# A change to a kernel

A Trainium2 kernel in Tile for eight cores. Each change is traced through the code before it is run; then its result is given, and at the end why.

## The inputs

From the reference program:

~~~python
D_MODEL = 1024
BATCH = 1
SEQ = 512
DEPTH = 2
N_BRANCH = 4
BRANCH_W = 256
SGU_GROUPS = 4
SGU_GD = BRANCH_W // SGU_GROUPS
SGU_CHUNK = 128
ATT_HEADS = 4
ATT_HD = 64
IDX_HEADS = 8
IDX_HD = 64
TOPK_MAX = 256
QBLOCK = 128
ROPE_THETA = 10000.0
MLSTM_HEADS = 4
MLSTM_HD = 64
MLSTM_CHUNK = 128
CONV_WIDTH = 3
D_FF = 4 * D_MODEL
EPS = 1e-6
SPLIT_SIZES = (
    BRANCH_W, BRANCH_W,
    ATT_HEADS * ATT_HD, ATT_HEADS * ATT_HD, ATT_HEADS * ATT_HD,
    IDX_HEADS * IDX_HD, IDX_HD, IDX_HEADS,
    MLSTM_HEADS * MLSTM_HD, MLSTM_HEADS * MLSTM_HD, MLSTM_HEADS * MLSTM_HD, MLSTM_HEADS * MLSTM_HD,
    MLSTM_HEADS, MLSTM_HEADS,
    BRANCH_W, BRANCH_W, BRANCH_W,
    N_BRANCH * D_MODEL,
)
IN_W = sum(SPLIT_SIZES)
kernel_name = "hybrid_gated_parallel_mixers"
_drawn_inputs = setup_float32
def setup_float32(seed: int = 0) -> dict:
    key = jax.random.key(0)
    ks = jax.random.split(key, 20)
    f32 = jnp.float32
    def nrm(k, shape, scale):
        return jax.random.normal(k, shape, f32) * scale
    def gain(k, shape):
        return 1.0 + 0.02 * jax.random.normal(k, shape, f32)
    f_bias = jnp.linspace(3.0, 6.0, MLSTM_HEADS, dtype=f32)[None, :] + 0.1 * jax.random.normal(ks[11], (DEPTH, MLSTM_HEADS), f32)
    return {
        "x": nrm(ks[0], (BATCH, SEQ, D_MODEL), 1.0),
        "ln_mix": gain(ks[1], (DEPTH, D_MODEL)),
        "w_in": nrm(ks[2], (DEPTH, D_MODEL, IN_W), D_MODEL ** -0.5),
        "sgu_norm": gain(ks[3], (DEPTH, BRANCH_W)),
        "sgu_w": nrm(ks[4], (DEPTH, SGU_GROUPS, SGU_CHUNK, SGU_CHUNK), SGU_CHUNK ** -0.5),
        "sgu_b": gain(ks[5], (DEPTH, SGU_GROUPS, SGU_CHUNK)),
        "q_norm": gain(ks[6], (DEPTH, ATT_HD)),
        "k_norm": gain(ks[7], (DEPTH, ATT_HD)),
        "kidx_norm": gain(ks[8], (DEPTH, IDX_HD)),
        "mlstm_i_bias": nrm(ks[10], (DEPTH, MLSTM_HEADS), 0.1),
        "mlstm_f_bias": f_bias,
        "mlstm_norm": gain(ks[12], (DEPTH, MLSTM_HEADS * MLSTM_HD)),
        "conv_w": nrm(ks[13], (DEPTH, CONV_WIDTH, BRANCH_W), CONV_WIDTH ** -0.5),
        "w_branch": nrm(ks[14], (DEPTH, N_BRANCH, BRANCH_W, D_MODEL), BRANCH_W ** -0.5),
        "w_out": nrm(ks[15], (DEPTH, D_MODEL, D_MODEL), D_MODEL ** -0.5),
        "ln_mlp": gain(ks[16], (DEPTH, D_MODEL)),
        "w_up": nrm(ks[17], (DEPTH, D_MODEL, D_FF), D_MODEL ** -0.5),
        "w_down": nrm(ks[18], (DEPTH, D_FF, D_MODEL), D_FF ** -0.5),
    }
def setup_float32(seed=0):
    import zlib
    import numpy as np
    out = dict(_drawn_inputs(seed))
    spreads = {}
    factors = {'sgu_norm': 8.0,
     'sgu_b': 6.31,
     'q_norm': 8.0,
     'k_norm': 8.0,
     'kidx_norm': 6.444,
     'mlstm_i_bias': 8.0,
     'mlstm_norm': 7.934}
    for name, (base, spread) in spreads.items():
        noise = np.random.default_rng([zlib.crc32(name.encode()), seed]).standard_normal(out[name].shape)
        drawn = base * np.exp(spread * noise) if base else spread * noise
        out[name] = __import__('jax').numpy.asarray(drawn.astype(out[name].dtype))
    for name, factor in factors.items():
        out[name] = (out[name] * factor).astype(out[name].dtype)
    return out
def setup_inputs():
    return {k: jnp.asarray(v).astype(jnp.bfloat16) for k, v in setup_float32(0).items()}
~~~

## The kernel

This version passes the check below. Parts that the changes do not touch are left out, as marked.

~~~python
import numpy as np
import concourse.bass as bass
from concourse import mybir
NC8 = 8
F16 = mybir.dt.float16
BF = mybir.dt.bfloat16
F32 = mybir.dt.float32
I16 = mybir.dt.int16
ACT = mybir.ActivationFunctionType
ALU = mybir.AluOpType
AX = mybir.AxisListType
ALL8 = ("core_a", "core_b", "hbm")
GROUPS = [list(range(8))]
EPS = 1e-6
NEG = -1e30
REPL = -3e38
NBR = 3664
CW = NBR // 8
O_AU, O_AV, O_BQ, O_BK, O_BV, O_QI, O_KI, O_WI = 0, 256, 512, 768, 1024, 1280, 1792, 1856
O_CQ, O_CK, O_CV, O_CO, O_CI, O_CF, O_DB, O_DC, O_DX = 1864, 2120, 2376, 2632, 2888, 2892, 2896, 3152, 3408
def input_shard_spec():
    return {
        "ln_mlp": (None, ALL8),
        "w_branch": (None, None, None, ALL8),
        "w_out": (None, None, ALL8),
        "w_up": (None, None, ALL8),
        "w_down": (None, ALL8, None),
        "sgu_w": (None, None, "hbm", None),
        "sgu_b": (None, None, "hbm"),
    }
def _tables():
# ... lines 32 to 43 left out
    for c in range(8):
# ... lines 45 to 56 left out
        f32[c, :, 306:370] = np.tile(cT, (4, 1))
        f32[c, :, 370:434] = np.tile(np.concatenate([-sT, sT], 0), (2, 1))
        sel = np.zeros((128, 4, 128), np.float32)
        for tt in range(4):
# ... lines 61 to 65 left out
        f16[c, :, 128:256] = np.tile(np.eye(64), (2, 2))
# ... lines 67 to 69 left out
        f16[c, :, 512:576] = np.tile(np.eye(64), (2, 1))
# ... lines 71 to 76 left out
        f16[c, 0:64, 704:832] = np.tile(np.eye(64), (1, 2))
# ... lines 78 to 84 left out
        bias[c, 0:64, 256:512] = np.tile(mb, (1, 4))
        e2 = np.tile(np.eye(64), (1, 2))
# ... lines 87 to 89 left out
def kernel(tc, ins, outs):
    nc = tc.nc
    V, S, G, PE = nc.vector, nc.scalar, nc.gpsimd, nc.tensor
# ... lines 93 to 98 left out
    with contextlib.ExitStack() as st:
        cp = st.enter_context(tc.sbuf_pool(name="const", bufs=1))
        wp = st.enter_context(tc.sbuf_pool(name="wts", bufs=2))
        bp = st.enter_context(tc.sbuf_pool(name="big", bufs=1))
        sp = st.enter_context(tc.sbuf_pool(name="work", bufs=1))
        pb = st.enter_context(tc.psum_pool(name="pbig", bufs=4))
        ps = st.enter_context(tc.psum_pool(name="psml", bufs=4))
        def pbig(shape=(128, 512), dt=F32, name="pbt"):
            return pb.tile(list(shape), dt, name=name, tag="pb")
        def psml(shape, dt=F32, name="pst"):
            return ps.tile(list(shape), dt, name=name, tag="ps")
        pid = nc.sync.partition_id()
        pidv = nc.vector.partition_id()
        idb = cp.tile([128, 128], BF, name="idb")
        idbf = idb[:]
        xf = bp.tile([128, 4, 1024], BF, name="xf", tag="g8", bufs=2)
        lnr = cp.tile([8, 128], BF, name="lnr")
# ... lines 116 to 120 left out
        c32 = cp.tile([128, t32.shape[2]], F32, name="c32")
        c16 = cp.tile([128, t16.shape[2]], F16, name="c16")
        cbf = cp.tile([128, tbf.shape[2]], BF, name="cbf")
# ... lines 124 to 126 left out
        id16, fold16, swap16 = c16[:, 0:128], c16[:, 128:256], c16[:, 256:384]
# ... lines 128 to 135 left out
        onesbf = cp.tile([128, 1], BF, name="onesbf")
        V.memset(onesbf[:], 1.0)
        mhalf = cp.tile([128, 16], F32, name="mhalf")
        G.memset(mhalf[:], -0.5)
        ones128 = cp.tile([128, 128], F16, name="ones128")
        V.memset(ones128[:], 1.0)
        ones128 = ones128[:]
        oh = cp.tile([4, 4, 64], F32, name="oh")
        ones16 = cp.tile([1, 64], BF, name="ones16")
        V.memset(ones16[:], 1.0)
        LW = []
        def alloc_w():
            w = {}
            w["w1"] = wp.tile([128, 8, CW], BF, name="w1", bufs=1)
            w["wq"] = wp.tile([128, 8, 512], BF, name="wq", bufs=1)
            w["wk"] = wp.tile([128, 8, 72], BF, name="wk", bufs=1)
            w["wf"] = wp.tile([128, 8, 8], BF, name="wf")
            w["wg"] = wp.tile([128, 8, 4, 128], BF, name="wg", bufs=1)
            w["wb"] = wp.tile([128, 4, 2, 128], BF, name="wb", bufs=1)
            w["wo"] = wp.tile([128, 8, 128], BF, name="wo", bufs=1)
            w["wu"] = wp.tile([128, 8, 512], BF, name="wu", bufs=1)
            w["wd"] = wp.tile([128, 4, 1024], BF, name="wd", bufs=1)
            w["gx"] = wp.tile([128, 2], BF, name="gx")
            w["gk"] = wp.tile([128, 1], BF, name="gk")
            w["qkg"] = wp.tile([64, 2, 64], BF, name="qkg")
            w["sg"] = wp.tile([64, 256], BF, name="sg", bufs=1)
            w["mn"] = wp.tile([64, 256], BF, name="mn", bufs=1)
            w["cw"] = wp.tile([128, 2, 3], BF, name="cw")
            w["ifb"] = wp.tile([4, 2], BF, name="ifb")
            w["sw"] = wp.tile([64, 4, 128], BF, name="sw", bufs=1)
            w["sbb"] = wp.tile([1, 4, 64], BF, name="sbb")
            return w
        def dep(load, after):
            if after is not None:
                tc.add_manual_dep(load.ins, after.ins.name,
                                  mybir.DependencyInfo(mybir.DependencyClass.Sync, mybir.DependencyReason.DATA))
        def load_tiny(l, after):
            w = LW[l]
            q = nc.sync
            dep(q.dma_start(out=w["ifb"][:, 0:1], in_=ins["mlstm_i_bias"][l].rearrange("(p o) -> p o", o=1)), after)
            dep(q.dma_start(out=w["ifb"][:, 1:2], in_=ins["mlstm_f_bias"][l].rearrange("(p o) -> p o", o=1)), after)
            dep(q.dma_start(out=w["gx"][:, 0:1], in_=ins["ln_mix"][l, bass.ds(pid * 128, 128)].rearrange("(p o) -> p o", o=1)), after)
            dep(q.dma_start(out=w["gx"][:, 1:2], in_=ins["ln_mlp"][l].rearrange("(p o) -> p o", o=1)), after)
# ... lines 179 to 201 left out
        def load_big(l, names, after=None):
# ... lines 203 to 237 left out
            def __init__(self, dsts, sems=None):
                self.cm = tc.collective(replica_groups=GROUPS, shared_outs=dsts, sems=sems or len(dsts))
                self.cc = self.cm.__enter__()
                self.i = 0
            def send(self, dst, src, **kw):
                sem = self.cc.sems[self.i]
                self.i += 1
                inc = self.cc.remote_dma_broadcast_einops(dst, src, remote_sem=sem, **kw)
                self.cc.wait_inc(sem, inc, acquire=[dst])
                return self.cc.last_trigger
            def close(self):
                self.cm.__exit__(None, None, None)
        AG = dict(repeat="R p f -> S p R f")
        def prep0(l):
            w = LW[l]
            gk32 = wp.tile([128, 1], F32, name="gk32")
            G.tensor_scalar(out=gk32[:], in0=w["gk"][:], scalar1=0.125, scalar2=0.0, op0=ALU.mult, op1=ALU.add)
            w["gk32"] = gk32
        def prep0x(l):
            w = LW[l]
            gx32 = wp.tile([128, 3], F32, name="gx32")
            G.tensor_copy(out=gx32[:, 0:2], in_=w["gx"][:])
            G.tensor_scalar(out=gx32[:, 2:3], in0=w["gx"][:, 1:2], scalar1=0.5, scalar2=0.0, op0=ALU.mult, op1=ALU.add)
            w["gx32"] = gx32
            ifb = wp.tile([4, 2], F32, name="ifb32")
            G.tensor_copy(out=ifb[:], in_=w["ifb"][:])
            w["ifb32"] = ifb
        def prep(l):
            w = LW[l]
            wki = wp.tile([128, 8, 128], F16, name="wki", bufs=1)
            wm = wp.tile([128, 8], F32, name="wm", bufs=1)
# ... lines 269 to 276 left out
            wsm = wp.tile([128, 8, 16], BF, name="wsm")
# ... lines 278 to 280 left out
        def prepc(l):
            w = LW[l]
            gk32 = w["gk32"]
            csg = wp.tile([128, 512], F32, name="csg", bufs=1)
            S.activation(out=csg[:], in_=cs16, func=ACT.Copy, scale=gk32[:, 0:1])
            w["csg"] = csg
        def prep2(l):
            w = LW[l]
            cw32 = wp.tile([128, 2, 3], F32, name="cw32")
            G.tensor_copy(out=cw32[:], in_=w["cw"][:])
            w["cw32"] = cw32
            cq = wp.tile([64, 2, 64], F16, name="cq")
            sq = wp.tile([64, 2, 64], F16, name="sq")
# ... lines 294 to 299 left out
        def prepw(l):
            w = LW[l]
            cw32 = w["cw32"]
            cwd = wp.tile([128, 2, 3, 128], F16, name="cwd", bufs=1)
            for a_ in range(2):
                for k_ in range(3):
                    S.activation(out=cwd[:, a_, k_, :], in_=id16, func=ACT.Copy, scale=cw32[:, a_, k_:k_ + 1])
            w["cwd"] = cwd
        def prep2c(l):
            w = LW[l]
            sm = wp.tile([64, 4, 128], F16, name="sm", bufs=1)
            G.tensor_tensor(out=sm[:], in0=w["sw"][:], in1=sgmask.unsqueeze(1).broadcast_to([64, 4, 128]), op=ALU.mult)
            w["sm"] = sm
            mn = wp.tile([64, 256], F32, name="mnh", bufs=1)
            G.tensor_scalar(out=mn[:], in0=w["mn"][:], scalar1=0.5, scalar2=0.0, op0=ALU.mult, op1=ALU.add)
            w["mnh"] = mn
            sb = wp.tile([1, 4, 64], BF, name="sb")
            G.tensor_scalar(out=sb[:], in0=w["sbb"][:], scalar1=0.5, scalar2=0.0, op0=ALU.mult, op1=ALU.add)
            w["sb"] = sb
        def prep2b(l):
            w = LW[l]
            pT = psml([64, 4, 2, 64], F16)
            for g in range(4):
                for h in range(2):
                    PE.transpose(pT[:, g, h, :], w["sm"][:, g, 64 * h:64 * h + 64], id16[0:64, 0:64])
            wT = wp.tile([64, 2, 4, 64], F16, name="wT", bufs=1)
            wtm = wp.tile([64, 4, 64], F16, name="wtm", bufs=1)
            S.activation(out=wT[:, 0], in_=pT[:, :, 0, :], func=ACT.Copy, scale=c32[0:64, 304:305])
            S.activation(out=wtm[:], in_=pT[:, :, 0, :], func=ACT.Copy, scale=c32[0:64, 305:306])
            w["wT"] = wT
            return lambda: V.tensor_tensor(out=wT[:, 1], in0=pT[:, :, 1, :], in1=wtm[:], op=ALU.add)
        def perm(ap, tt):
            return ap[:, 128 * tt:128 * tt + 128]
        def warm(n, pj=None):
            if pj is None:
                pj = psml([128, 512])
            for _ in range(n):
                PE.matmul(pj[:], lhsT=idbf, rhs=cbf[:, 0:512], start=True, stop=True)
            return pj
        def new_x():
            return [bp.tile([128, 8, 256], F16, name="Xh%d" % h) for h in range(2)]
        def new_sta():
            return sp.tile([128, 8, 4], F32, name="sta", bufs=2)
        def new_h(dt, name, **kw):
            return [bp.tile([128, 256], dt, name=name + str(h), **kw) for h in range(2)]
        def send_x(blk, h, X, xg):
            blk.send(X[h][:], xg[h][:], **AG)
        def send_stats(blk, sta, xcur):
            pst = psml([128, 4])
            for h in range(2):
                xq = sp.tile([128, 256], BF, name="xq", bufs=2)
                S.activation(out=xq[:], in_=xcur[h][:], func=ACT.Square)
                for tt in range(2):
                    PE.matmul(pst[:, 2 * h + tt:2 * h + tt + 1], lhsT=perm(xq[:], tt), rhs=onesbf[:], start=True, stop=True)
            sts = sp.tile([128, 4], F32, name="sts", bufs=2)
            V.tensor_copy(out=sts[:], in_=pst[:])
            return blk.send(sta[:], sts[:], **AG)
        def stats(sta, ss=None):
            if ss is None:
                ss = sp.tile([128, 4], F32, name="ss", bufs=2)
                V.tensor_reduce(out=ss[:], in_=sta[:].rearrange("p r t -> p t r"), axis=AX.X, op=ALU.add)
            ms = sp.tile([128, 4], F32, name="ms", bufs=2)
            V.tensor_scalar(out=ms[:], in0=ss[:], scalar1=1.0 / 1024, scalar2=EPS, op0=ALU.mult, op1=ALU.add)
            rs = rsqrt(ms[:], [128, 4], "rs", bufs=2)
            return ms, rs
        def to16(a, shape, name):
            r = sp.tile(shape, F16, name=name, bufs=2)
            V.tensor_copy(out=r[:], in_=a)
            return r
        def mkdiag(vals, n=2):
            dg = sp.tile([128, n, 128], F16, name="dg", bufs=2)
            for tt in range(n):
                V.tensor_scalar(out=dg[:, tt, :], in0=id16, scalar1=vals[:, tt:tt + 1], scalar2=None, op0=ALU.mult)
            return dg
        def rowmm(pr, dg, n=2):
            for tt in range(n):
                PE.matmul(perm(pr, tt), lhsT=ones128, rhs=dg[:, tt, :], start=True, stop=True)
        def rsqrt(ms, shape, name, bufs=1, dt=F32):
            r = sp.tile(shape, dt, name=name, bufs=bufs)
            G.tensor_tensor(out=r[:], in0=ms, in1=mhalf[0:shape[0], 0:shape[1]], op=ALU.pow)
            return r
        ET = mybir.EngineType
        st.enter_context(tc.manual_schedule(engines={ET.PE, ET.DVE, ET.Activation, ET.Pool}))
        M1i = bp.tile([128, 150], I16, name="M1")
        M1 = M1i[:].bitcast(F16)
        R1i = bp.tile([128, 9, 150], I16, name="R1")
        R1 = R1i[:].bitcast(F16)
        R2 = bp.tile([64, 9, 256], F16, name="R2")
        G.memset(R1i[:, 0, :], 0)
        G.memset(R2[:, 0, :], 0.0)
        v1 = bp.tile([64, 4, 65], F16, name="v1")
        G.memset(v1[:], 1.0)
        qbd = bp.tile([128, 2, 2, 64], F16, name="qbd")
        aqbd = bp.tile([128, 2, 2, 64], F16, name="aqbd")
        iqbd = bp.tile([128, 4, 2, 64], F16, name="iqbd")
        cbd = bp.tile([128, 2, 2, 65], F16, name="cbd")
# ... lines 396 to 399 left out
        act0 = cp.tile([128, 1], F32, name="act0")
        S.activation(out=act0[:], in_=onesbf[:], func=ACT.Exp)
        X = new_x()
        ss4 = cp.tile([128, 4], F32, name="ss4")
        xj = bp.tile([128, 4, 512], BF, name="xj", tag="s4")
        def stat0(t):
            S.activation(out=xj[:, 0:2].rearrange("p a b -> p (a b)"), in_=xf[:, t, :], func=ACT.Square, accum_out=ss4[:, t:t + 1])
        pln = psml([128, 8], BF)
        PE.transpose(pln[:], lnr[:], idbf[0:8, 0:8])
        gx8 = cp.tile([128, 8], F32, name="gx8")
        V.tensor_copy(out=gx8[:], in_=pln[:])
# ... lines 411 to 427 left out
        xin = sp.tile([128, 4, 128], BF, name="xin", tag="qkr")
        def own_x():
            px = psml([128, 4, 128], BF)
            for t in range(4):
                PE.transpose(px[:, t, :], xin[:, t, :], idbf)
            for h in range(2):
                S.copy(out=xs[h][:], in_=px[:, 2 * h:2 * h + 2].rearrange("p t c -> p (t c)"))
        for l in range(2):
            w = LW[l]
            Q = bp.tile([64, NBR], F16, name="Q")
            Qr = Q[:].rearrange("p (r f) -> p r f", r=8)
            Vr = bp.tile([128, 4, 256], F16, name="Vr")
            kTa = bp.tile([128, 8, 128], F16, name="kTa")
            YA = bp.tile([128, 8, 384], F16, name="YA", tag="g8", bufs=2)
            YBA = bp.tile([128, 8, 128], F16, name="YBA")
            ba = Block([Qr, Vr[:], R1i[:, 1:9, :], kTa[:], R2[:, 1:9, :], YA[:], YBA[:]])
            rss = []
            def rs_t(tt):
                return rss[0][:, tt:tt + 1]
            Psend = bp.tile([128, 4, CW], F16, name="Psend", tag="s4")
            pps = {}
            def proj(tt, k0=0, k1=8):
                if k0 == 0:
                    pps[tt] = pbig()
                pp = pps[tt]
                for k in range(k0, k1):
                    PE.matmul(pp[:, 0:CW], lhsT=perm(X[tt // 2][:, k, :], tt % 2), rhs=w["w1"][:, k, :], start=(k == 0), stop=(k == 7))
            def pevac(tt):
                S.activation(out=Psend[:, tt, :], in_=pps[tt][:, 0:CW], func=ACT.Copy, scale=rs_t(tt))
            pki = [pbig([128, 256]), pbig([128, 256])]
            Xo = bp.tile([128, 8, 64], F16, name="Xo")
            sqk = [sp.tile([64, 256], BF, name="sqk%d" % h) for h in range(2)]
            kit = sp.tile([128, 512], F16, name="kit", tag="gth")
# ... lines 461 to 467 left out
            def keys():
                for h in range(2):
                    V.tensor_tensor(out=kit[:, 256 * h:256 * h + 256], in0=pki[h][:], in1=w["csg"][:, 256 * h:256 * h + 256], op=ALU.mult)
                    S.activation(out=sqk[h][:], in_=pki[h][0:64, :], func=ACT.Square)
# ... lines 472 to 475 left out
            vm = sp.tile([128, 4], F32, name="vm")
            V.tensor_scalar(out=vm[:], in0=ms[:], scalar1=EPS, scalar2=None, op0=ALU.mult)
            if l == 1:
                keys()
            else:
                V.tensor_copy(out=xin[:], in_=xf[:, :, bass.ds(pidv * 128, 128)])
            rs16 = to16(rs4[:], [128, 4], "rs16")
            pown = psml([64, 16])
            for k in range(8):
# ... lines 485 to 489 left out
            qiF = sp.tile([128, 4, 64], F16, name="qiF")
            S.copy(out=qiF[:], in_=pqi[:])
            prs = psml([128, 1])
            for tt in range(4):
                PE.matmul(prs[:], lhsT=sel16[:, tt, :], rhs=rs16[:, tt:tt + 1], start=(tt == 0), stop=(tt == 3))
            pv = psml([128, 4])
            for tt in range(4):
                PE.matmul(pv[:, tt:tt + 1], lhsT=perm(sqk[tt // 2][:], tt % 2), rhs=onesbf[0:64], start=True, stop=True)
            pkd = pbig()
            PE.matmul(pkd[:], lhsT=fold16, rhs=kit[:], start=True, stop=True)
            if l == 1:
                proj(0, 4, 6)
            rsq = sp.tile([128, 1], F32, name="rsq")
            V.tensor_copy(out=rsq[:], in_=prs[:])
            own = sp.tile([64, 16], F32, name="own")
            V.tensor_scalar(out=own[:], in0=pown[:], scalar1=rsq[0:64, 0:1], scalar2=None, op0=ALU.mult)
            wi16 = sp.tile([64, 8], F16, name="wi16")
            V.tensor_copy(out=wi16[:], in_=own[:, 0:8])
            vk = sp.tile([128, 4], F32, name="vk")
# ... lines 509 to 512 left out
            dgk = sp.tile([128, 4, 128], F16, name="dgk", tag="scw")
            G.tensor_tensor(out=dgk[:], in0=id16.unsqueeze(1).broadcast_to([128, 4, 128]),
                            in1=rk[:].unsqueeze(2).broadcast_to([128, 4, 128]), op=ALU.mult)
            if l == 0:
                G.tensor_copy(out=oh[:], in_=id32[0:4, 0:4].unsqueeze(2).broadcast_to([4, 4, 64]))
            dgr = sp.tile([128, 4, 128], F16, name="dgr", tag="E_")
            G.tensor_tensor(out=dgr[:], in0=id16.unsqueeze(1).broadcast_to([128, 4, 128]),
                            in1=rs16[:].unsqueeze(2).broadcast_to([128, 4, 128]), op=ALU.mult)
            kid = sp.tile([128, 512], F16, name="kid", tag="ge")
            S.copy(out=kid[:], in_=pkd[:])
            psw = psml([128, 4, 64], name="psw")
            PE.matmul(psw[:].rearrange("p j t -> p (j t)"), lhsT=swap16, rhs=qiF[:].rearrange("p j t -> p (j t)"), start=True, stop=True)
            pw = psml([128, 8])
            pif = psml([4, 2, 64])
            PE.transpose(pif[:, 1, :], own[:, 12:16], id32[0:64, 0:64])
            PE.transpose(pif[:, 0, :], own[:, 8:12], id32[0:64, 0:64])
            PE.matmul(pw[:], lhsT=dup16, rhs=wi16[:], start=True, stop=True)
            qa = sp.tile([128, 4, 64], F32, name="qa", tag="ra")
            qb = sp.tile([128, 4, 64], F32, name="qb", tag="rb")
            V.tensor_tensor(out=qa[:], in0=pqi[:], in1=cosT.unsqueeze(1).broadcast_to([128, 4, 64]), op=ALU.mult)
            fr = sp.tile([4, 64], F32, name="fr")
            V.tensor_scalar(out=fr[:], in0=pif[:, 1, :], scalar1=w["ifb32"][:, 1:2], scalar2=None, op0=ALU.add)
            V.tensor_tensor(out=qb[:], in0=psw[:], in1=sinT.unsqueeze(1).broadcast_to([128, 4, 64]), op=ALU.mult)
            na = sp.tile([4, 64], F32, name="na")
            V.scalar_tensor_tensor(out=na[:], in0=fr[:], scalar=-1.0, in1=fr[:], op0=ALU.mult, op1=ALU.min)
# ... lines 538 to 544 left out
            wcol = sp.tile([128, 4], F16, name="wcol")
# ... lines 546 to 548 left out
            wsel = sp.tile([128, 4, 64], F16, name="wsel")
            V.tensor_tensor(out=wsel[:], in0=row16.unsqueeze(1).broadcast_to([128, 4, 64]),
                            in1=wcol[:].unsqueeze(2).broadcast_to([128, 4, 64]), op=ALU.mult)
            ir = sp.tile([4, 64], F32, name="ir")
            V.tensor_scalar(out=ir[:], in0=pif[:, 0, :], scalar1=w["ifb32"][:, 0:1], scalar2=None, op0=ALU.add)
            H = bp.tile([128, 8, 512], F16, name="H", tag="g8", bufs=2)
            Rb = bp.tile([128, 512], F16, name="Rb")
            def hmul(i, eng=V):
                h, k0 = i // 2, 4 * (i % 2)
                eng.tensor_tensor(out=H[:, k0:k0 + 4, 256 * h:256 * h + 256], in0=X[h][:, k0:k0 + 4, :],
                                  in1=Rb[:, 256 * h:256 * h + 256].unsqueeze(1).broadcast_to([128, 4, 256]), op=ALU.mult)
            rls = []
            for j in range(4):
                pi = pbig() if j < 1 else psml([128, 512])
                PE.matmul(pi[:], lhsT=iqbd[:, j].rearrange("p h t -> p (h t)"), rhs=kid[:], start=True, stop=True)
                rl = sp.tile([128, 512], F16, name="rl", tag="rl", bufs=4)
                if j % 2 == 1:
                    S.activation(out=rl[:], in_=pi[:], func=ACT.Relu, scale=rsq[:, 0:1])
                else:
                    V.tensor_scalar(out=rl[:], in0=pi[:], scalar1=0.0, scalar2=rsq[:, 0:1], op0=ALU.max, op1=ALU.mult)
                rls.append(rl)
            prk = psml([128, 256])
            for tt in range(4):
                PE.matmul(prk[64 * (tt // 2):64 * (tt // 2) + 64, 128 * (tt % 2):128 * (tt % 2) + 128], lhsT=ones128[:, 0:64], rhs=dgk[:, tt, :], start=True, stop=True)
            RK = sp.tile([128, 256], F32, name="RK")
            S.copy(out=RK[:], in_=prk[:])
            ea = sp.tile([4, 64], F32, name="ea")
            S.activation(out=ea[:], in_=na[:], func=ACT.Exp)
            la = sp.tile([4, 64], F32, name="la")
            S.activation(out=la[:], in_=ea[:], func=ACT.Ln, bias=1.0)
            dmy = sp.tile([4, 1], F32, name="dmy")
# ... lines 580 to 584 left out
            sc = sp.tile([128, 256], F32, name="sc")
            V.tensor_tensor(out=sc[:], in0=psc2[:], in1=RK[:], op=ALU.mult)
            V.tensor_tensor(out=sc[:], in0=sc[:], in1=cbias, op=ALU.add)
            prb = psml([128, 512])
            for tt in range(4):
                PE.matmul(perm(prb[:], tt), lhsT=ones128, rhs=dgr[:, tt, :], start=True, stop=True)
            S.copy(out=Rb[:], in_=prb[:])
            hmul(2, G)
            hmul(3, G)
            if l == 0:
                prep2c(0)
            if l == 0:
                proj(0)
                pevac(0)
                proj(1)
            else:
                proj(1, 3, 8)
            pevac(1)
# ... lines 603 to 605 left out
            TG = bp.tile([128, 4, 512], F16, name="TG")
            pgs = {}
            def gate(i):
                pg = pbig()
                pgs[i] = pg
                for k in range(8):
                    PE.matmul(pg[:], lhsT=w["wg"][:, k, i, :], rhs=H[:, k, :], start=(k == 0), stop=(k == 7))
            def gact(i):
                S.activation(out=TG[:, i, :], in_=pgs[i][:], func=ACT.Tanh, scale=0.5)
            scw = sp.tile([128, 256], F32, name="scw", tag="scw")
            m8 = sp.tile([128, 128], F32, name="m8")
            def topk_steps():
                for r in range(16):
                    cur = sc if r == 0 else scw
                    V.max(out=m8[:, 8 * r:8 * r + 8], in_=cur[:])
                    yield
                    if r < 15:
                        V.match_replace(out=scw[:], in_to_replace=m8[:, 8 * r:8 * r + 8], in_values=cur[:], imm_value=REPL)
                        yield
            tk = topk_steps()
            def T(n=1):
                for _ in range(n):
                    next(tk, None)
            T()
            T(3)
            lf = sp.tile([4, 64], F32, name="lf")
            V.scalar_tensor_tensor(out=lf[:], in0=fr[:], scalar=0.0, in1=la[:], op0=ALU.min, op1=ALU.subtract)
            T()
            bb = sp.tile([4, 64], F32, name="bb")
            V.tensor_tensor_scan(out=bb[:], data0=ones32[0:4, 0:64], data1=lf[:], initial=0.0, op0=ALU.mult, op1=ALU.add)
            T()
            gl = sp.tile([4, 64], F32, name="gl")
            V.tensor_tensor(out=gl[:], in0=ir[:], in1=bb[:], op=ALU.subtract)
            T()
            cm = sp.tile([4, 64], F32, name="cm")
            V.tensor_tensor_scan(out=cm[:], data0=ones32[0:4, 0:64], data1=gl[:], initial=-1e38, op0=ALU.mult, op1=ALU.max)
            T()
            nmc = sp.tile([4, 1], F32, name="nmc")
            V.tensor_scalar(out=nmc[:], in0=cm[:, 63:64], scalar1=-1.0, scalar2=None, op0=ALU.mult)
            wk = sp.tile([4, 64], F32, name="wk")
            S.activation(out=wk[:], in_=gl[:], func=ACT.Exp, bias=nmc[:, 0:1])
            dd = sp.tile([4, 8], F32, name="dd")
            V.tensor_scalar(out=dd[:, 0:4], in0=id32[0:4, 0:4], scalar1=bb[:, 63:64], scalar2=None, op0=ALU.mult)
            V.tensor_scalar(out=dd[:, 4:8], in0=id32[0:4, 0:4], scalar1=cm[:, 63:64], scalar2=None, op0=ALU.mult)
            hmul(0)
            hmul(1)
# ... lines 652 to 654 left out
            wkt = sp.tile([64, 4], F16, name="wkt")
            V.tensor_copy(out=wkt[:], in_=pwk[:])
            psc = psml([128, 8])
            PE.matmul(psc[:], lhsT=ones32[0:4, :], rhs=dd[:], start=True, stop=True)
            if l == 0:
                own_x()
            gate(0)
            T()
            V.tensor_copy(out=M1i[:, 130:146].bitcast(F32), in_=psc[:])
# ... lines 664 to 667 left out
            ba.send(Vr[:], Q[:, O_BV:O_BV + 256], repeat="R (t j) c -> S (R j) t c", sizes=dict(t=4, j=16))
            S.copy(out=v1[:, :, 0:64], in_=Q[:, O_CV:O_CV + 256].rearrange("p (h d) -> p h d", h=4))
            qk2 = sp.tile([64, 512], F32, name="qk2", tag="t2k", bufs=3)
            S.activation(out=qk2[:], in_=Q[:, O_BQ:O_BQ + 512], func=ACT.Square)
            kw = sp.tile([64, 4, 64], F16, name="kw")
            V.tensor_tensor(out=kw[:], in0=Q[:, O_CK:O_CK + 256].rearrange("p (h d) -> p h d", h=4),
                            in1=wkt[:].unsqueeze(2).broadcast_to([64, 4, 64]), op=ALU.mult)
            pdT = psml([128, 6, 64], F16)
            for j in range(6):
                PE.transpose(pdT[:, j, :], Q[:, O_DB + 128 * j:O_DB + 128 * j + 128], id16[0:64, 0:64])
            pst = psml([128, 2, 2, 65])
            for j in range(2):
                PE.matmul(pst[:, j].rearrange("p a b -> p (a b)"), lhsT=kw[:, 2 * j:2 * j + 2, :].rearrange("p h d -> p (h d)"),
                          rhs=v1[:, 2 * j:2 * j + 2, :].rearrange("p h d -> p (h d)"), start=True, stop=True)
            qks = Q[:, O_BQ:O_BQ + 512].rearrange("p (a h d) -> p a h d", a=2, h=4)
            ra = sp.tile([64, 2, 4, 64], F16, name="ra", tag="ra")
            rb = sp.tile([64, 2, 4, 64], F16, name="rb", tag="rb")
            G.tensor_tensor(out=ra[:], in0=qks, in1=w["cqg"][:].unsqueeze(2).broadcast_to([64, 2, 4, 64]), op=ALU.mult)
            dT = sp.tile([128, 6, 64], F16, name="dT")
            S.copy(out=dT[:], in_=pdT[:])
            M1s = M1[:, 0:130].rearrange("p (a e) -> p a e", a=2)
            S.copy(out=M1s[0:64], in_=pst[0:64, :, 0, :])
            S.copy(out=M1s[64:128], in_=pst[64:128, :, 1, :])
            for h in range(2):
                G.tensor_tensor(out=rb[:, :, :, 32 * h:32 * h + 32], in0=qks[:, :, :, 32 - 32 * h:64 - 32 * h],
                                in1=w["sqg"][:, :, 32 * h:32 * h + 32].unsqueeze(2).broadcast_to([64, 2, 4, 32]), op=ALU.mult)
            G.tensor_tensor(out=ra[:], in0=ra[:], in1=rb[:], op=ALU.add)
            nst = sp.tile([64, 8], F32, name="nst")
            V.tensor_reduce(out=nst[:], in_=qk2[:].rearrange("p (h d) -> p h d", h=8), axis=AX.X, op=ALU.add)
            T()
            nms = sp.tile([64, 8], F32, name="nms")
            V.tensor_scalar(out=nms[:], in0=nst[:], scalar1=1.0 / 64, scalar2=EPS, op0=ALU.mult, op1=ALU.add)
            zT = sp.tile([128, 2, 66], F16, name="zT")
# ... lines 701 to 705 left out
            qkr = sp.tile([64, 8, 64], F16, name="qkr", tag="qkr")
# ... lines 707 to 714 left out
            gx2 = sp.tile([64, 512], F32, name="gx2", tag="t2k", bufs=3)
            c0 = 0.7978845608028654
            S.activation(out=gx2[:], in_=Q[:, 0:512], func=ACT.Square, scale=(0.044715 * c0) ** 0.5)
            cqT = sp.tile([128, 4, 64], F16, name="cqT")
# ... lines 719 to 722 left out
            to = sp.tile([64, 256], F32, name="to", tag="t1k", bufs=4)
            S.activation(out=to[:], in_=Q[:, O_CO:O_CO + 256], func=ACT.Tanh, scale=0.5)
            T()
            gin = sp.tile([64, 512], F32, name="gin", tag="t2k", bufs=3)
            V.scalar_tensor_tensor(out=gin[:], in0=gx2[:], scalar=c0, in1=Q[:, 0:512], op0=ALU.add, op1=ALU.mult)
            gth = sp.tile([64, 512], F16, name="gth", tag="gth")
# ... lines 729 to 731 left out
            ge = sp.tile([64, 512], F16, name="ge", tag="ge")
            V.scalar_tensor_tensor(out=ge[:, 256:512], in0=gth[:, 256:512], scalar=1.0, in1=Q[:, 256:512], op0=ALU.add, op1=ALU.mult)
            gvs = sp.tile([64, 256], F32, name="gvs", tag="t1k", bufs=4)
            G.tensor_tensor(out=gvs[:], in0=ge[:, 256:512], in1=w["sg"][:], op=ALU.mult)
            junk = sp.tile([64, 256], F32, name="junk", tag="t1k", bufs=4)
            vms = sp.tile([64, 2], F32, name="vms")
# ... lines 738 to 742 left out
            Mk = sp.tile([128, 128], F16, name="Mk")
# ... lines 744 to 756 left out
            be = sp.tile([128, 4, 8], F32, name="be")
            V.tensor_copy(out=be[:], in_=sc8[:, 0])
            T()
            bi = sp.tile([128, 32], F32, name="bi")
            V.tensor_tensor_scan(out=bi[:], data0=seg, data1=be[:].rearrange("p h r -> p (h r)"), initial=0.0, op0=ALU.mult, op1=ALU.add)
            T()
            bs = sp.tile([128, 4, 8], F32, name="bs")
            V.tensor_tensor(out=bs[:], in0=bi[:].rearrange("p (h r) -> p h r", h=4), in1=be[:], op=ALU.subtract)
            V.tensor_tensor(out=be[:], in0=be[:], in1=jflag.unsqueeze(1).broadcast_to([128, 4, 8]), op=ALU.mult)
            tj = sp.tile([128, 4, 8], F32, name="tj")
            V.tensor_tensor(out=tj[:], in0=sc8[:, 1], in1=bs[:], op=ALU.subtract)
            bsum = sp.tile([128, 4], F32, name="bsum")
# ... lines 769 to 772 left out
            M2 = sp.tile([64, 256], F16, name="M2")
# ... lines 774 to 776 left out
            gp = sp.tile([128, 4], F32, name="gp")
# ... lines 778 to 782 left out
            e2 = sp.tile([128, 8, 2], F32, name="e2")
# ... lines 784 to 788 left out
            so = sp.tile([64, 256], F32, name="so", tag="t1k", bufs=4)
            G.tensor_tensor(out=so[:], in0=to[:], in1=w["mnh"][:], op=ALU.mult)
            G.tensor_tensor(out=so[:], in0=so[:], in1=w["mnh"][:], op=ALU.add)
            mp = sp.tile([4, 4], F32, name="mp")
# ... lines 793 to 795 left out
            mp4 = sp.tile([4, 1], F32, name="mp4")
            T()
            V.tensor_reduce(out=mp4[:], in_=mp[:], axis=AX.X, op=ALU.add)
            G_ = sp.tile([4, 64], F32, name="G_")
            V.tensor_scalar(out=G_[:], in0=cm[:], scalar1=mp4[:, 0:1], scalar2=-1.0, op0=ALU.max, op1=ALU.mult)
            ct = sp.tile([128, 8, 2, 65], F16, name="ct")
# ... lines 802 to 806 left out
            wie = sp.tile([4, 2, 64], F32, name="wie")
            S.activation(out=wie[:, 0, :], in_=G_[:], func=ACT.Exp, bias=mp4[:, 0:1])
            T()
            mt = sp.tile([4, 64], F32, name="mt")
# ... lines 811 to 817 left out
            E_ = sp.tile([64, 256], F32, name="E_", tag="E_")
# ... lines 819 to 828 left out
            YS = bp.tile([128, 6, 64], F16, name="YS")
            prev = sp.tile([64, 256], F16, name="prev")
            V.tensor_copy(out=zT[:, :, 0:2].unsqueeze(1), in_=R1[:, bass.ds(pidv, 1), 146:150].rearrange("p o (a e) -> p o a e", a=2))
            At = sp.tile([64, 4, 64], F16, name="At")
# ... lines 833 to 839 left out
            gact(1)
            gact(2)
            gact(3)
            wt_add()
            T(2)
            wt = sp.tile([64, 2, 4], F32, name="wt")
            V.tensor_copy(out=wt[:], in_=pwi[:])
            tot = sp.tile([64, 4, 65], F32, name="tot")
            V.tensor_tensor(out=tot[:], in0=pin[:], in1=wt[:, 0, :].unsqueeze(2).broadcast_to([64, 4, 65]), op=ALU.mult)
            T()
            V.tensor_tensor(out=tot[:], in0=pia[:], in1=tot[:], op=ALU.add)
            T()
            V.tensor_copy(out=prev[:].unsqueeze(1), in_=R2[:, bass.ds(pidv, 1), :])
            pgu = psml([128, 2, 64], F16)
            for j in range(2):
                PE.transpose(pgu[:, j, :], ge[:, 128 * j:128 * j + 128], id16[0:64, 0:64])
            guT = sp.tile([128, 2, 64], F16, name="guT")
            S.copy(out=guT[:], in_=pgu[:])
            pzc = psml([128, 2, 64])
            for a in range(2):
# ... lines 860 to 862 left out
            for g in range(4):
                o = pm[64 * (g % 2):64 * (g % 2) + 64, g // 2, :]
                PE.matmul(o, lhsT=prev[:, 64 * g:64 * g + 64], rhs=w["wT"][:, 0, g, :], start=True, stop=False)
                PE.matmul(o, lhsT=M2[:, 64 * g:64 * g + 64], rhs=w["wT"][:, 1, g, :], start=False, stop=False)
                PE.matmul(o, lhsT=ones16[:], rhs=w["sb"][:, g, :], start=False, stop=True)
            den = sp.tile([64, 4], F32, name="den")
            V.scalar_tensor_tensor(out=den[:], in0=tot[:, :, 64], scalar=-1.0, in1=tot[:, :, 64], op0=ALU.mult, op1=ALU.max)
            T()
            V.tensor_tensor(out=den[:], in0=den[:], in1=wt[:, 1, :], op=ALU.max)
            rec = sp.tile([64, 4], F32, name="rec")
# ... lines 873 to 875 left out
            hc = sp.tile([64, 4, 64], F32, name="hc", tag="t1k", bufs=4)
            V.tensor_tensor(out=hc[:], in0=tot[:, :, 0:64], in1=rec[:].unsqueeze(2).broadcast_to([64, 4, 64]), op=ALU.mult)
            hq = sp.tile([64, 4, 64], F32, name="hq", tag="t1k", bufs=4)
            S.activation(out=hq[:], in_=hc[:], func=ACT.Square)
            hs = sp.tile([64, 4, 64], F32, name="hs", tag="t1k", bufs=4)
# ... lines 881 to 883 left out
            hm = sp.tile([64, 4], F32, name="hm")
# ... lines 885 to 890 left out
            kT = kTa[:].rearrange("p r (a t j) -> p a t r j", a=2, t=4)
            pls = [pbig(), pbig()]
            for j in range(2):
                PE.matmul(pls[j][:], lhsT=aqbd[:, j].rearrange("p a t -> p (a t)"), rhs=kT[:, j], start=True, stop=False)
            warm(4)
            mB = sp.tile([64, 128], F32, name="mB")
            V.tensor_copy(out=mB[:, 0:127], in_=m8[64:128, 0:127][:, ::-1])
            V.tensor_copy(out=mB[:, 127:128], in_=m8[64:128, 127:128])
            mm_ = sp.tile([64, 128], F32, name="mm_")
            V.tensor_tensor(out=mm_[:, 0:127], in0=m8[0:64, 0:127], in1=mB[:, 0:127], op=ALU.min)
            V.tensor_tensor(out=mm_[:, 127:128], in0=m8[0:64, 127:128], in1=mB[:, 127:128], op=ALU.max)
            thr = sp.tile([128, 1], F32, name="thr")
            thm = sp.tile([64, 1], F32, name="thm")
# ... lines 904 to 906 left out
            nb = sp.tile([128, 256], BF, name="nb")
            V.tensor_scalar(out=nb[:], in0=sc[:], scalar1=thr[:, 0:1], scalar2=NEG, op0=ALU.is_lt, op1=ALU.mult)
            yc = sp.tile([64, 256], F16, name="yc")
            V.tensor_tensor(out=yc[:].rearrange("p (h d) -> p h d", h=4), in0=hs[:], in1=hr[:].unsqueeze(2).broadcast_to([64, 4, 64]), op=ALU.mult)
            for s in range(2):
                PE.matmul(pls[0][:, 256 * s:256 * s + 256], lhsT=msel[:, s, :], rhs=nb[:], start=False, stop=(s == 1))
            pyc = psml([128, 2, 64], F16)
            for j in range(2):
                PE.transpose(pyc[:, j, :], yc[:, 128 * j:128 * j + 128], id16[0:64, 0:64])
            for s in range(2):
                PE.matmul(pls[1][:, 256 * s:256 * s + 256], lhsT=msel[:, s, :], rhs=nb[:], start=False, stop=(s == 1))
            warm(3)
            S.copy(out=YS[:, 2:4], in_=pyc[:])
            ba.send(YA[:], YS[:].rearrange("p a t -> p (a t)"), **AG)
            T(40)
            YB = sp.tile([128, 2, 64], F16, name="YB")
# ... lines 923 to 925 left out
            mm = bp.tile([128, 4, 512], F16, name="mm", tag="s4")
            pzs = {}
            def branch(i):
                pz4 = pbig()
                pzs[i] = pz4
                for k in range(2):
                    rhs = YBv[:, k] if i == 1 else YAv[:, {0: 0, 2: 2, 3: 4}[i] + k]
                    PE.matmul(pz4[:], lhsT=w["wb"][:, i, k, :], rhs=rhs, start=(k == 0), stop=(k == 1))
            def bgate(i, h):
                hsl = slice(256 * h, 256 * h + 256)
                V.scalar_tensor_tensor(out=mm[:, i, hsl], in0=TG[:, i, hsl], scalar=1.0, in1=pzs[i][:, hsl], op0=ALU.add, op1=ALU.mult)
            def bfin(h):
                pz4 = pbig([128, 256])
                for k in range(2):
                    PE.matmul(pz4[:], lhsT=w["wb"][:, 1, k, :], rhs=YBv[:, k, 2 * h:2 * h + 2], start=(k == 0), stop=(k == 1))
                hsl = slice(256 * h, 256 * h + 256)
                V.scalar_tensor_tensor(out=mm[:, 1, hsl], in0=TG[:, 1, hsl], scalar=1.0, in1=pz4[:], op0=ALU.add, op1=ALU.mult)
                V.tensor_tensor(out=Ms[h][:], in0=mm[:, 0, hsl], in1=mm[:, 1, hsl], op=ALU.add)
                return bm.send(MA[h][:], Ms[h][:], **AG)
            for j in range(2):
                mx = sp.tile([128, 1], F32, name="mx", bufs=2)
                V.tensor_reduce(out=mx[:], in_=pls[j][:], axis=AX.X, op=ALU.max)
                V.tensor_scalar(out=mx[:], in0=mx[:], scalar1=-0.125, scalar2=None, op0=ALU.mult)
                Pm = sp.tile([128, 512], F16, name="Pm", tag="rl", bufs=4)
                sm_ = sp.tile([128, 1], F32, name="sm_", bufs=2)
                S.activation(out=Pm[:], in_=pls[j][:], func=ACT.Exp, scale=0.125, bias=mx[:, 0:1], accum_out=sm_[:])
                Pms.append((Pm, sm_))
            dgns = []
            for j in range(2):
                Pm, sm_ = Pms[j]
                rcs = sp.tile([128, 1], F32, name="rcs", bufs=2)
                V.reciprocal(out=rcs[:], in_=sm_[:])
                dgn = sp.tile([128, 128], F16, name="dgn", bufs=2)
                V.tensor_scalar(out=dgn[:], in0=id16, scalar1=rcs[:, 0:1], scalar2=None, op0=ALU.mult)
                dgns.append(dgn)
            ppts = []
# ... lines 962 to 967 left out
            for j in range(2):
                ppt = ppts[j]
                PT = sp.tile([128, 4, 128], F16, name="PT", tag="rl", bufs=4)
# ... lines 971 to 973 left out
            for j in range(2):
                PT = PTs[j]
# ... lines 976 to 984 left out
            g4 = lambda n, dt: [bp.tile([128, 8, 256], dt, name=n + str(h), tag="g4", bufs=4) for h in range(2)]
            MA = g4("MA", F16)
            X2, sta2 = new_x(), new_sta()
            DR = g4("DR", BF)
# ... lines 989 to 1021 left out
            U = [bp.tile([128, 4, 256], BF, name="U%d" % h, tag="U", bufs=2) for h in range(2)]
# ... lines 1023 to 1025 left out
            def r2row(h):
                pr2 = psml([128, 256])
                rowmm(pr2[:], dg2[h])
                S.copy(out=R2b[h][:], in_=pr2[:])
            pus = []
            def relu2(i):
                h, f, pu = pus[i]
                ur = sp.tile([128, 256], F32, name="ur", bufs=2)
                V.scalar_tensor_tensor(out=ur[:], in0=pu[:], scalar=0.0, in1=R2b[h][:], op0=ALU.max, op1=ALU.mult)
                S.activation(out=U[h][:, f, :], in_=ur[:], func=ACT.Square)
# ... lines 1036 to 1049 left out
            DS = [bp.tile([128, 8, 256], BF, name="DS%d" % h, tag="g8", bufs=2) for h in range(2)]
            x1g = [bp.tile([128, 256], F32, name="x1g%d" % h, tag="xsg%d" % h) for h in range(2)]
# ... lines 1052 to 1069 left out
            if l == 0:
# ... lines 1071 to 1073 left out
                X = MA
                xg, xs = new_h(F16, "xg"), new_h(F32, "xs")
            else:
                OA = [MA[h][:].rearrange("p a b -> p (a b)").bitcast(BF).rearrange("p (t r c) -> p t r c", t=2, r=8) for h in range(2)]
# ... lines 1078 to 1082 left out
            for h in range(2):
# ... lines 1084 to 1100 left out
                else:
                    os_ = sp.tile([128, 2, 128], BF, name="os_", bufs=2)
# ... lines 1103 to 1117 left out
~~~

## The check

Each version is built for the chip and then run in the instruction-level simulator with its race detector on. The run must end, and the outputs must be finite and agree with the reference within bounds. A version can fail by a data race, a semaphore race, a deadlock, NaN or inf, wrong values, a read of memory that it has not written, or a refusal by the build. The simulator fills memory that was never written with NaN and refuses most reads of bytes that still belong to an earlier tile. Tile gives a tile its slot at its first write; tiles of one tag take their slots in the order in which the code first writes them, while other ready work may be reordered; a deadlock over slots is found when the kernel is built.

## Change 1, to the kernel above

~~~diff
--- before.py
+++ after.py
@@ -515,9 +515,8 @@
                             in1=rk[:].unsqueeze(2).broadcast_to([128, 4, 128]), op=ALU.mult)
             if l == 0:
                 G.tensor_copy(out=oh[:], in_=id32[0:4, 0:4].unsqueeze(2).broadcast_to([4, 4, 64]))
-            dgr = sp.tile([128, 4, 128], F16, name="dgr", tag="E_")
-            G.tensor_tensor(out=dgr[:], in0=id16.unsqueeze(1).broadcast_to([128, 4, 128]),
-                            in1=rs16[:].unsqueeze(2).broadcast_to([128, 4, 128]), op=ALU.mult)
+            hrs = sp.tile([128, 4], F32, name="hrs")
+            G.tensor_scalar(out=hrs[:], in0=rs4[:], scalar1=0.5, scalar2=0.0, op0=ALU.mult, op1=ALU.add)
             kid = sp.tile([128, 512], F16, name="kid", tag="ge")
             S.copy(out=kid[:], in_=pkd[:])
             psw = psml([128, 4, 64], name="psw")
@@ -551,12 +550,6 @@
                             in1=wcol[:].unsqueeze(2).broadcast_to([128, 4, 64]), op=ALU.mult)
             ir = sp.tile([4, 64], F32, name="ir")
             V.tensor_scalar(out=ir[:], in0=pif[:, 0, :], scalar1=w["ifb32"][:, 0:1], scalar2=None, op0=ALU.add)
-            H = bp.tile([128, 8, 512], F16, name="H", tag="g8", bufs=2)
-            Rb = bp.tile([128, 512], F16, name="Rb")
-            def hmul(i, eng=V):
-                h, k0 = i // 2, 4 * (i % 2)
-                eng.tensor_tensor(out=H[:, k0:k0 + 4, 256 * h:256 * h + 256], in0=X[h][:, k0:k0 + 4, :],
-                                  in1=Rb[:, 256 * h:256 * h + 256].unsqueeze(1).broadcast_to([128, 4, 256]), op=ALU.mult)
             rls = []
             for j in range(4):
                 pi = pbig() if j < 1 else psml([128, 512])
@@ -585,12 +578,6 @@
             sc = sp.tile([128, 256], F32, name="sc")
             V.tensor_tensor(out=sc[:], in0=psc2[:], in1=RK[:], op=ALU.mult)
             V.tensor_tensor(out=sc[:], in0=sc[:], in1=cbias, op=ALU.add)
-            prb = psml([128, 512])
-            for tt in range(4):
-                PE.matmul(perm(prb[:], tt), lhsT=ones128, rhs=dgr[:, tt, :], start=True, stop=True)
-            S.copy(out=Rb[:], in_=prb[:])
-            hmul(2, G)
-            hmul(3, G)
             if l == 0:
                 prep2c(0)
             if l == 0:
@@ -604,14 +591,22 @@
                 proj(tt)
                 pevac(tt)
             TG = bp.tile([128, 4, 512], F16, name="TG")
+            TGt = bp.tile([128, 4, 4, 128], F16, name="TGt", tag="g8", bufs=2)
             pgs = {}
-            def gate(i):
+            def gate(tt):
                 pg = pbig()
-                pgs[i] = pg
+                pgs[tt] = pg
                 for k in range(8):
-                    PE.matmul(pg[:], lhsT=w["wg"][:, k, i, :], rhs=H[:, k, :], start=(k == 0), stop=(k == 7))
-            def gact(i):
-                S.activation(out=TG[:, i, :], in_=pgs[i][:], func=ACT.Tanh, scale=0.5)
+                    PE.matmul(pg[:], lhsT=perm(X[tt // 2][:, k, :], tt % 2), rhs=w["wg"][:, k].rearrange("p i c -> p (i c)"), start=(k == 0), stop=(k == 7))
+            def gact(tt):
+                S.activation(out=TGt[:, tt].rearrange("p i c -> p (i c)"), in_=pgs[tt][:], func=ACT.Tanh, scale=hrs[:, tt:tt + 1])
+            pgT = {}
+            def gtr(tt):
+                pgT[tt] = psml([128, 4, 128], F16)
+                for i in range(4):
+                    PE.transpose(pgT[tt][:, i, :], TGt[:, tt, i, :], id16)
+            def gev(tt):
+                S.copy(out=TG[:, :, 128 * tt:128 * tt + 128], in_=pgT[tt][:])
             scw = sp.tile([128, 256], F32, name="scw", tag="scw")
             m8 = sp.tile([128, 128], F32, name="m8")
             def topk_steps():
@@ -647,8 +642,6 @@
             dd = sp.tile([4, 8], F32, name="dd")
             V.tensor_scalar(out=dd[:, 0:4], in0=id32[0:4, 0:4], scalar1=bb[:, 63:64], scalar2=None, op0=ALU.mult)
             V.tensor_scalar(out=dd[:, 4:8], in0=id32[0:4, 0:4], scalar1=cm[:, 63:64], scalar2=None, op0=ALU.mult)
-            hmul(0)
-            hmul(1)
             T(3)
             pwk = psml([64, 4])
             PE.transpose(pwk[:], wk[:], id32[0:4, 0:4])
@@ -888,6 +881,8 @@
             hr = rsqrt(hm[:], [64, 4], "hr")
             T(2)
             T(40)
+            for tt in range(4):
+                gtr(tt)
             kT = kTa[:].rearrange("p r (a t j) -> p a t r j", a=2, t=4)
             pls = [pbig(), pbig()]
             for j in range(2):
@@ -917,6 +912,10 @@
                 PE.matmul(pls[1][:, 256 * s:256 * s + 256], lhsT=msel[:, s, :], rhs=nb[:], start=False, stop=(s == 1))
             warm(3)
             S.copy(out=YS[:, 2:4], in_=pyc[:])
+            gev(0)
+            gev(1)
+            gev(2)
+            gev(3)
             ba.send(YA[:], YS[:].rearrange("p a t -> p (a t)"), **AG)
             T(40)
             YB = sp.tile([128, 2, 64], F16, name="YB")
~~~

### Trace

1. The diff in order.
 - Hunk 1: `dgr` (work tag `E_`) goes; `hrs` [128,4] F32 comes, written by GpSimd from `rs4`.
 - Hunk 2: `H` (tag `g8`), `Rb` and `hmul` go.
 - Hunk 3: the `prb` PSUM tile, its four matmuls, the copy to `Rb`, `hmul(2, G)` and `hmul(3, G)` go.
 - Hunk 4: `TGt` (tag `g8`) comes; `gate`/`gact` now go by token tile; `gtr` takes a `psml` tile per token tile, and `gev` copies it into `TG`.
 - Hunk 5: `hmul(0)`, `hmul(1)` go.
 - Hunk 6: four `gtr` calls stand before the `pls` matmuls.
 - Hunk 7: four `gev` calls stand after `S.copy(out=YS[:, 2:4], in_=pyc[:])`.

2. `hrs`: is its source ready and the operand legal? `rs4` is already read by `to16(rs4[:], [128, 4], "rs16")` in this iteration ahead of the new line, so its bytes exist. SBUF to SBUF on GpSimd with two immediates is the form of `gk32`. `hrs[:, tt:tt + 1]` is a [128,1] scale, one value per token partition, and ScalarE takes such a pointer operand. This closes.

3. `gate(tt)`: stationary operand `X[tt // 2][:, k, 128*(tt%2) : +128]`, K=128 and M=128 tokens; moving operand `w["wg"][:, k]`, [4,128] flattened to 512 contiguous columns. The output is [128 tokens, 512] F32 = 2048 bytes, one bank. For tt=0 it is X[0] columns 0..127, for tt=2 X[1] columns 0..127, for tt=3 X[1] columns 128..255. F16 against BF is what `proj` pairs.

4. Values: formerly tanh(0.5 · wgᵀ(X·rs)). Now tanh(0.5·rs[token] · Xᵀwg), with rs on the partition axis, as `pevac` applies it. `TGt[:, tt, i, :]` is [token, c]; its transpose is [c, token] and lands in `TG[:, i, 128*tt...]`. The algebra agrees.

5. Tag `g8`, two slots: `TGt` is 4·4·128·2 = 4096 bytes where `H` had 8192, and `xf` and `DS` hold the tag near 8 KiB, so nothing grows. First writes in layer 0 run `xf`, `YA`, `TGt`, `DS`. `TGt` needs `xf` free; the printed reader of `xf` in the loop, the `xin` copy, is far ahead. `DS` needs `TGt` free, whose last reader is `gtr(3)`, also ahead. No trouble from this tag by itself.

6. Does `X` live long enough? Its reads now reach `gate(3)`. `X2` from `new_x()` shares the names `Xh0`/`Xh1`, but its lines come after the branch code, later than the gates. Tile waits for the readers. Closes.

7. PSUM slots of tag `ps`: `psml` draws on `tc.psum_pool(... bufs=4)`, four banks; the other four are `pb`. `pgT[tt]` is [128,4,128] F16, 1024 bytes padded to one bank. The four calls in `for tt in range(4): gtr(tt)` therefore take all four `ps` slots, in whatever rotation: once `gtr(3)` has written, pgT[0], pgT[1], pgT[2] and pgT[3] hold them all. Each is freed only after its `gev`, its sole reader.

8. What asks for `ps` next? After the `gtr` loop PE runs `pls` (tag `pb`, two tiles), then `warm(4)`. With `pj is None` it does `pj = psml([128, 512])`, a fifth tile of the tag. Its first matmul must have pgT[0]'s slot, so it must wait for `gev(0)`.

9. Where does `gev(0)` stand on ScalarE? Directly after `S.copy(out=YS[:, 2:4], in_=pyc[:])`. That copy reads `pyc = psml([128, 2, 64], F16)`, written by `PE.transpose(pyc[:, j, :], ...)`, which stands in the PE stream after `warm(4)`.

10. Could either queue step around the other? `st.enter_context(tc.manual_schedule(engines={ET.PE, ET.DVE, ET.Activation, ET.Pool}))` covers both PE and Activation, so their streams keep code order. On the chip the Trainium skill's TensorE page says matmuls start and complete in program order, only weight loads being pulled ahead, and that ScalarE is strict FIFO. Even with PE reordering allowed, `pyc` is itself a `ps` tile whose first write follows `pj`'s in the tag order and needs a slot after it.

11. The chain by hand: `warm(4)` matmul 1 waits for the release of pgT[0]; the release waits for `gev(0)`; `gev(0)` waits behind the `YS` copy on ScalarE; that copy waits for the `pyc` transposes; these wait on PE behind `warm(4)`. The circle closes in layer 0 with no data-dependent branch. If other `ps` tiles were still live at `gtr`, things would only be tighter.

12. Does an unseen line break the circle? Lines 904 to 906 sit after `warm(4)` in code order, ahead of `nb`; they cannot read pgT, which only `gev` reads. The printed diff has no other `gev` call. The circle stands.

13. Remaining places. `pgs` on tag `pb`: the printed `gact(1)`, `gact(2)`, `gact(3)` precede `pls`, and index 0's `gact` call is in an omitted line as before. `bgate` reads `TG` after the `gev` lines, a tracked dependency. The removed `dgr` leaves tag `E_` with the smaller `E_` tile; the removed `prb` frees one slot earlier on. Removing `hmul` takes away waits on `H`.

14. Weighing: the arithmetic, the shapes and the SBUF tags hold, but the four transposed gate tiles fill the `ps` tag while the instruction that frees one is queued behind work depending on a fifth and sixth tile of it. That is certain on every run and is met while slots are assigned at build. The forecast is a deadlock over PSUM slots.

Verdict before the run: it deadlocks (chance of passing: 4 in 100).

### Result

The version deadlocked.

~~~text
concourse.bass_interp.DeadlockException: Deadlock detected!
Tile pst_909 (needed by I-910, InstMatmult from kernel.py::337) is waiting for a slot of tag 'ps' of pool 'psml' (bufs=4); all of that tag's slots are held by pst_885, pst_890, pst_895, pst_900.
If the tiles on a line above must be live at the same time, raise bufs= for their tag or give some of them another tag.
Core 0, ins I-911, InstMatmult from kernel.py::337 deadlocked waiting for instruction I-910, InstMatmult from kernel.py::337 to start in instruction I-911
Core 0, ins I-912, InstMatmult from kernel.py::337 deadlocked waiting for instruction I-911, InstMatmult from kernel.py::337 to start in instruction I-912
Core 0, ins I-929, InstMatmult from kernel.py::907 deadlocked waiting for instruction I-913, InstMatmult from kernel.py::337 to start in instruction I-929
Core 0, ins I-930, InstMatmult from kernel.py::907 deadlocked waiting for instruction I-929, InstMatmult from kernel.py::907 to start in instruction I-930
Core 0, ins I-932, InstMatmult from kernel.py::910 deadlocked waiting for instruction I-930, InstMatmult from kernel.py::907 to start in instruction I-932
Core 0, ins I-932, InstMatmult from kernel.py::910 deadlocked waiting for instruction I-910, InstMatmult from kernel.py::337 to start in instruction I-932
Core 0, ins I-933, InstMatmult from kernel.py::910 deadlocked waiting for instruction I-932, InstMatmult from kernel.py::910 to start in instruction I-933
Core 0, ins I-933, InstMatmult from kernel.py::910 deadlocked waiting for instruction I-910, InstMatmult from kernel.py::337 to start in instruction I-933
Core 0, ins I-934, InstMatmult from kernel.py::912 deadlocked waiting for instruction I-933, InstMatmult from kernels/tile_own_5
~~~

## Trying a fix

Steps 7 to 11 found this fault. `pst_909`, needed by I-910, is the `pj` tile of `warm(4)`; the holders `pst_885`, `pst_890`, `pst_895` and `pst_900` are the four `pgT` tiles. Their copies must enter the ScalarE stream before the one that needs `pyc`. The message is cut at I-934.

~~~diff
--- before.py
+++ after.py
@@ -884,4 +884,5 @@
             for tt in range(4):
                 gtr(tt)
+                gev(tt)
             kT = kTa[:].rearrange("p r (a t j) -> p a t r j", a=2, t=4)
             pls = [pbig(), pbig()]
@@ -913,8 +914,4 @@
             warm(3)
             S.copy(out=YS[:, 2:4], in_=pyc[:])
-            gev(0)
-            gev(1)
-            gev(2)
-            gev(3)
             ba.send(YA[:], YS[:].rearrange("p a t -> p (a t)"), **AG)
             T(40)
~~~

Each `gev(tt)` now waits only for its own `gtr(tt)`, whose input comes from an earlier `gact`, so the four `ps` slots come free without `pyc`, and `warm(4)` can start. No tile is added, and `TG` is still complete before `bgate`. What remains is a fault the deadlock hid: the place of `gact(0)` and the later gates on left-out lines, or rounding from the new gate order. The algebra agrees, so a pass is likely. Chance of passing: 86 in 100.

The patched version passed the check.

The pass confirms that placing each `gev` behind its `gtr` opens the circle, and the new gate arithmetic stays; the patched version was not run on a chip. It cures the fault, giving up only the copies' late place behind the `YS` copy. "Their copies must enter" is too wide: by the printed lines, `warm(4)` needs `gev(0)` alone moved. No run tested that, nor shows where `gact(0)` stands.

## Why change 1 failed

The check's text says that a tile takes its slot at its first write. That a slot comes free only when every access to its tile is done is Tile's rule, which that text does not state; that the freeing reads stand too late comes from the code.

Before the change the gates needed no transpose: `gact` wrote `TG` directly from a `pb` tile, so no `ps` tile waited for a late copy when `warm(4)` asked for its own.

On a chip. The build stops while the instructions are being ordered, so no program exists and nothing reaches a chip.

The trace in hindsight. Steps 7 to 11 decided it, and the patched version bears them out.

Step 10's remark on the tag order of `pj` and `pyc` is true but not needed, since `manual_schedule` already fixes PE.

Step 5 is false in saying that `DS` holds tag `g8` near 8 KiB: each `DS` tile has 8·256·2 = 4096 bytes per partition. `xf`, with 4·1024·2 = 8192, keeps the slot size by itself, so the conclusion that nothing grows stands. Step 13 calls the `E_` tile smaller than `dgr`; it has half the partitions but the same 1024 bytes on each, so the slot does not shrink. Neither slip touches the finding.

Step 13 rested on a left-out line for the `gact` call of index 0, and step 12 on lines 904 to 906. The patched version keeps the new gate arithmetic, so its pass settles steps 2 to 4 for the simulator.

To carry over. When a change makes several PSUM tiles of one tag live together, count them against `bufs`. For each later tile of the tag that would find no slot free, check that the access which frees one for it does not wait, directly or through its engine's fixed order, on anything that depends on that later tile.
